# Ordering one late weight split behind the PSUM evacuation in the second layer's seven-product down projection

A Trainium2 kernel in Tile, reviewed for correctness before it was run.

## The reference

~~~python
import math
import jax
import jax.numpy as jnp
from jax import lax
import numpy as np
D_MODEL = 1024
BATCH = 1
SEQ = 512
DEPTH = 2
N_A_LAYERS = DEPTH // 2
N_B_LAYERS = DEPTH - N_A_LAYERS
MEM_LEN = 256
MEM_HEADS = 4
MEM_HEAD_DIM = 64
MEM_W = MEM_HEADS * MEM_HEAD_DIM
MIX_W = D_MODEL
MAIN_W = MIX_W - MEM_W
GLA_HEADS = 4
GLA_DV = MAIN_W // GLA_HEADS
GLA_DK = GLA_DV // 2
GLA_RANK = 16
GLA_GATE_NORM = 16.0
GLA_CHUNK = 16
NSA_HEADS = 12
NSA_GROUPS = 4
NSA_HEAD_DIM = MAIN_W // NSA_HEADS
NSA_REP = NSA_HEADS // NSA_GROUPS
CMP_BLOCK = 32
CMP_STRIDE = 16
CMP_HIDDEN = 128
SEL_BLOCK = 64
SEL_TOPK = 16
WINDOW = 512
Q_BLOCK = 64
REL_BUCKETS = 32
REL_MAX_DIST = 128
FFN_DIM = 2816
CONV_WIDTH = 3
EPS = 1e-6
GLA_SIZES = (GLA_HEADS * GLA_DK, GLA_HEADS * GLA_DK, GLA_HEADS * GLA_DV, GLA_HEADS * GLA_DV, GLA_RANK, MEM_W)
GLA_IN = sum(GLA_SIZES)
NSA_SIZES = (NSA_HEADS * NSA_HEAD_DIM, NSA_HEADS * 3, MEM_W)
NSA_IN = sum(NSA_SIZES)
SHARED_KV_W = 6 * NSA_GROUPS * NSA_HEAD_DIM
kernel_name = 'hybrid_gla_nsa_yoco_trunk'
def rmsnorm(x, g):
    xf = x.astype(jnp.float32)
    y = xf * lax.rsqrt(jnp.mean(xf * xf, axis=-1, keepdims=True) + EPS)
    return (y * g.astype(jnp.float32)).astype(x.dtype)
def split_cols(x, sizes):
    out = []
    start = 0
    for n in sizes:
        out.append(x[..., start:start + n])
        start += n
    return out
def rel_bucket(dist):
    dist = jnp.maximum(dist, 0)
    max_exact = REL_BUCKETS // 2
    large = max_exact + (jnp.log(jnp.maximum(dist, 1).astype(jnp.float32) / max_exact)
                         / math.log(REL_MAX_DIST / max_exact) * (REL_BUCKETS - max_exact)).astype(jnp.int32)
    large = jnp.minimum(large, REL_BUCKETS - 1)
    return jnp.where(dist < max_exact, dist, large)
def masked_softmax(s, mask):
    s = jnp.where(mask, s.astype(jnp.float32), -1e30)
    m = jnp.max(s, axis=-1, keepdims=True)
    p = jnp.where(mask, jnp.exp(s - m), 0.0)
    return p / jnp.maximum(jnp.sum(p, axis=-1, keepdims=True), 1e-30)
def gla_mixer(q, k, v, log_a, g_out, out_norm):
    dtype = v.dtype
    B, S = q.shape[0], q.shape[1]
    C = GLA_CHUNK
    N = S // C
    def chunked(t):
        return t.reshape(B, N, C, GLA_HEADS, t.shape[-1]).transpose(0, 3, 1, 2, 4).astype(jnp.float32)
    qc = chunked(q) * GLA_DK ** -0.5
    kc = chunked(k)
    vc = chunked(v)
    b = lax.cumsum(chunked(log_a), axis=3)
    causal = jnp.tril(jnp.ones((C, C), dtype=bool))
    diff = b[..., :, None, :] - b[..., None, :, :]
    decay = jnp.exp(jnp.where(causal[:, :, None], diff, -jnp.inf))
    attn = jnp.einsum('bhnid,bhnjd,bhnijd->bhnij', qc, kc, decay)
    o_intra = jnp.einsum('bhnij,bhnjv->bhniv', attn, vc)
    b_last = b[..., -1:, :]
    q_in = qc * jnp.exp(b)
    k_out = kc * jnp.exp(b_last - b)
    a_last = jnp.exp(b_last[..., 0, :])
    def step(state, inp):
        qi, ki, vi, ai = inp
        o = jnp.einsum('bhcd,bhdv->bhcv', qi, state)
        state = ai[..., None] * state + jnp.einsum('bhcd,bhcv->bhdv', ki, vi)
        return state, o
    xs = (jnp.moveaxis(q_in, 2, 0), jnp.moveaxis(k_out, 2, 0), jnp.moveaxis(vc, 2, 0), jnp.moveaxis(a_last, 2, 0))
    state0 = jnp.zeros((B, GLA_HEADS, GLA_DK, GLA_DV), jnp.float32)
    _, o_inter = lax.scan(step, state0, xs)
    o = o_intra + jnp.moveaxis(o_inter, 0, 2)
    o = o.transpose(0, 2, 3, 1, 4).reshape(B, S, GLA_HEADS, GLA_DV)
    o = rmsnorm(o, out_norm) * jax.nn.silu(g_out.astype(jnp.float32))
    return o.reshape(B, S, GLA_HEADS * GLA_DV).astype(dtype)
def mem_attention(q, mem_kv):
    B, S = q.shape[0], q.shape[1]
    M = mem_kv.shape[1]
    k, v = split_cols(mem_kv, (MEM_W, MEM_W))
    qh = q.reshape(B, S, MEM_HEADS, MEM_HEAD_DIM)
    kh = k.reshape(B, M, MEM_HEADS, MEM_HEAD_DIM)
    vh = v.reshape(B, M, MEM_HEADS, MEM_HEAD_DIM)
    s = jnp.einsum('bshd,bmhd->bhsm', qh, kh).astype(jnp.float32) * MEM_HEAD_DIM ** -0.5
    p = jax.nn.softmax(s, axis=-1)
    o = jnp.einsum('bhsm,bmhd->bshd', p, vh.astype(jnp.float32))
    return o.reshape(B, S, MEM_W).astype(q.dtype)
def shared_kv(h, kv_norm, w_kv, cmp_pos, cmp_w1, cmp_b1, cmp_w2, cmp_b2):
    B, S = h.shape[0], h.shape[1]
    G, Dh = NSA_GROUPS, NSA_HEAD_DIM
    kv = (rmsnorm(h, kv_norm) @ w_kv).reshape(B, S, 6, G, Dh).transpose(2, 0, 3, 1, 4)
    NC = (S - CMP_BLOCK) // CMP_STRIDE + 1
    win = jnp.arange(NC)[:, None] * CMP_STRIDE + jnp.arange(CMP_BLOCK)[None, :]
    def compress(t, j):
        blocks = t[:, :, win] + cmp_pos[j]
        flat = blocks.reshape(B, G, NC, CMP_BLOCK * Dh)
        return jax.nn.silu(flat @ cmp_w1[j] + cmp_b1[j]) @ cmp_w2[j] + cmp_b2[j]
    kc = compress(kv[0], 0)
    vc = compress(kv[1], 1)
    return (kc, vc, kv[2], kv[3], kv[4], kv[5])
def nsa_mixer(q, gates, shared, rel_bias):
    kc, vc, ks, vs, kw, vw = shared
    B, S = q.shape[0], q.shape[1]
    G, R, Dh = NSA_GROUPS, NSA_REP, NSA_HEAD_DIM
    NC = kc.shape[2]
    NSB = S // SEL_BLOCK
    n_sel = min(SEL_TOPK, NSB)
    qg = (q * Dh ** -0.5).reshape(B, S, G, R, Dh).transpose(0, 2, 3, 1, 4)
    gg = gates.reshape(B, S, G, R, 3).transpose(0, 2, 3, 1, 4)
    kb = ks.reshape(B, G, NSB, SEL_BLOCK, Dh)
    vb = vs.reshape(B, G, NSB, SEL_BLOCK, Dh)
    kw_p = jnp.pad(kw, ((0, 0), (0, 0), (WINDOW, 0), (0, 0)))
    vw_p = jnp.pad(vw, ((0, 0), (0, 0), (WINDOW, 0), (0, 0)))
    cmp_start = jnp.arange(NC) * CMP_STRIDE
    cmp_end = cmp_start + CMP_BLOCK - 1
    sel_idx = jnp.arange(NSB)
    sel_start = sel_idx * SEL_BLOCK
    overlap = ((cmp_start[:, None] < sel_start[None, :] + SEL_BLOCK)
               & (cmp_end[:, None] >= sel_start[None, :])).astype(jnp.float32)
    tbl = rel_bias.astype(jnp.float32).reshape(REL_BUCKETS, G, R)
    g_idx = jnp.arange(G)[None, :, None, None]
    def common_bias(dist):
        return tbl[rel_bucket(dist)].transpose(2, 3, 0, 1)
    def group_bias(dist):
        return jnp.moveaxis(tbl[rel_bucket(dist), g_idx], -1, 2)
    def block(c):
        t0 = c * Q_BLOCK
        t = t0 + jnp.arange(Q_BLOCK)
        qb = lax.dynamic_slice_in_dim(qg, t0, Q_BLOCK, axis=3)
        gb = lax.dynamic_slice_in_dim(gg, t0, Q_BLOCK, axis=3)
        d_c = t[:, None] - cmp_end[None, :]
        s_c = jnp.einsum('bgrqd,bgkd->bgrqk', qb, kc).astype(jnp.float32) + common_bias(d_c)
        p_c = masked_softmax(s_c, d_c >= 0)
        o_c = jnp.einsum('bgrqk,bgkd->bgrqd', p_c, vc.astype(jnp.float32))
        imp = jnp.einsum('bgrqk,kj->bgqj', p_c, overlap)
        cur = (t // SEL_BLOCK)[:, None]
        jj = sel_idx[None, :]
        forced = (jj == 0) | (jj == cur) | (jj == cur - 1)
        score = jnp.where(forced, 1e4, jnp.where(jj <= cur, imp, -1.0))
        _, idx = lax.top_k(score, n_sel)
        gather = jax.vmap(jax.vmap(lambda blk, ix: blk[ix]))
        k_sel = gather(kb, idx).reshape(B, G, Q_BLOCK, n_sel * SEL_BLOCK, Dh)
        v_sel = gather(vb, idx).reshape(B, G, Q_BLOCK, n_sel * SEL_BLOCK, Dh)
        pos = (idx[..., None] * SEL_BLOCK + jnp.arange(SEL_BLOCK)).reshape(B, G, Q_BLOCK, n_sel * SEL_BLOCK)
        d_s = t[None, None, :, None] - pos
        s_s = jnp.einsum('bgrqd,bgqkd->bgrqk', qb, k_sel).astype(jnp.float32) + group_bias(d_s)
        p_s = masked_softmax(s_s, (d_s >= 0)[:, :, None])
        o_s = jnp.einsum('bgrqk,bgqkd->bgrqd', p_s, v_sel.astype(jnp.float32))
        kwb = lax.dynamic_slice_in_dim(kw_p, t0, WINDOW + Q_BLOCK, axis=2)
        vwb = lax.dynamic_slice_in_dim(vw_p, t0, WINDOW + Q_BLOCK, axis=2)
        s_pos = t0 - WINDOW + jnp.arange(WINDOW + Q_BLOCK)
        d_w = t[:, None] - s_pos[None, :]
        mask_w = (d_w >= 0) & (d_w < WINDOW) & (s_pos[None, :] >= 0)
        s_w = jnp.einsum('bgrqd,bgkd->bgrqk', qb, kwb).astype(jnp.float32) + common_bias(d_w)
        p_w = masked_softmax(s_w, mask_w)
        o_w = jnp.einsum('bgrqk,bgkd->bgrqd', p_w, vwb.astype(jnp.float32))
        o = gb[..., 0:1] * o_c + gb[..., 1:2] * o_s + gb[..., 2:3] * o_w
        return o.astype(q.dtype)
    out = lax.map(block, jnp.arange(S // Q_BLOCK))
    return out.transpose(1, 0, 4, 2, 3, 5).reshape(B, S, NSA_HEADS * Dh)
def conv_ffn(x, w_up, conv_w, conv_b, w_down):
    S = x.shape[1]
    u = x @ w_up
    u_pad = jnp.pad(u, ((0, 0), (CONV_WIDTH - 1, 0), (0, 0)))
    hc = conv_b
    for j in range(CONV_WIDTH):
        hc = hc + conv_w[j] * u_pad[:, j:j + S]
    a, b = split_cols(hc, (FFN_DIM, FFN_DIM))
    return (jax.nn.silu(a) * b) @ w_down
def setup_inputs(seed: int = 0) -> dict:
    key = jax.random.key(seed)
    ks = jax.random.split(key, 26)
    f32 = jnp.float32
    def nrm(k, shape, scale):
        return jax.random.normal(k, shape, f32) * scale
    def gain(k, shape):
        return 1.0 + 0.02 * jax.random.normal(k, shape, f32)
    res = (2.0 * DEPTH) ** -0.5
    return {
        'x': nrm(ks[0], (BATCH, SEQ, D_MODEL), 1.0),
        'mem': nrm(ks[1], (BATCH, MEM_LEN, D_MODEL), 1.0),
        'norm_mix': gain(ks[2], (DEPTH, D_MODEL)),
        'norm_mem': gain(ks[3], (DEPTH, D_MODEL)),
        'w_mem_kv': nrm(ks[4], (DEPTH, D_MODEL, 2 * MEM_W), D_MODEL ** -0.5),
        'w_out': nrm(ks[5], (DEPTH, MIX_W, D_MODEL), MIX_W ** -0.5 * res),
        'norm_ffn': gain(ks[6], (DEPTH, D_MODEL)),
        'w_up': nrm(ks[7], (DEPTH, D_MODEL, 2 * FFN_DIM), D_MODEL ** -0.5),
        'conv_w': nrm(ks[8], (DEPTH, CONV_WIDTH, 2 * FFN_DIM), CONV_WIDTH ** -0.5),
        'conv_b': nrm(ks[9], (DEPTH, 2 * FFN_DIM), 0.01),
        'w_down': nrm(ks[10], (DEPTH, FFN_DIM, D_MODEL), FFN_DIM ** -0.5 * res),
        'gla_w_in': nrm(ks[11], (N_A_LAYERS, D_MODEL, GLA_IN), D_MODEL ** -0.5),
        'gla_w_gate_up': nrm(ks[12], (N_A_LAYERS, GLA_RANK, GLA_HEADS * GLA_DK), GLA_RANK ** -0.5),
        'gla_b_gate': nrm(ks[13], (N_A_LAYERS, GLA_HEADS * GLA_DK), 0.01),
        'gla_out_norm': gain(ks[14], (N_A_LAYERS, GLA_DV)),
        'nsa_w_in': nrm(ks[15], (N_B_LAYERS, D_MODEL, NSA_IN), D_MODEL ** -0.5),
        'kv_norm': gain(ks[16], (D_MODEL,)),
        'w_kv_shared': nrm(ks[17], (D_MODEL, SHARED_KV_W), D_MODEL ** -0.5),
        'cmp_pos': nrm(ks[18], (2, CMP_BLOCK, NSA_HEAD_DIM), 0.1),
        'cmp_w1': nrm(ks[19], (2, CMP_BLOCK * NSA_HEAD_DIM, CMP_HIDDEN), (CMP_BLOCK * NSA_HEAD_DIM) ** -0.5),
        'cmp_b1': nrm(ks[20], (2, CMP_HIDDEN), 0.01),
        'cmp_w2': nrm(ks[21], (2, CMP_HIDDEN, NSA_HEAD_DIM), CMP_HIDDEN ** -0.5),
        'cmp_b2': nrm(ks[22], (2, NSA_HEAD_DIM), 0.01),
        'rel_bias': nrm(ks[23], (REL_BUCKETS, NSA_HEADS), 0.5),
        'final_norm': gain(ks[24], (D_MODEL,)),
    }
def reference(x, mem, norm_mix, norm_mem, w_mem_kv, w_out, norm_ffn, w_up, conv_w, conv_b, w_down,
              gla_w_in, gla_w_gate_up, gla_b_gate, gla_out_norm, nsa_w_in, kv_norm, w_kv_shared,
              cmp_pos, cmp_w1, cmp_b1, cmp_w2, cmp_b2, rel_bias, final_norm):
    B, S = x.shape[0], x.shape[1]
    h = x
    shared = None
    for i in range(DEPTH):
        if i == N_A_LAYERS:
            shared = shared_kv(h, kv_norm, w_kv_shared, cmp_pos, cmp_w1, cmp_b1, cmp_w2, cmp_b2)
        xn = rmsnorm(h, norm_mix[i])
        mem_kv = rmsnorm(mem, norm_mem[i]) @ w_mem_kv[i]
        if i < N_A_LAYERS:
            q, k, v, g, lr, mq = split_cols(xn @ gla_w_in[i], GLA_SIZES)
            log_a = jax.nn.log_sigmoid((lr @ gla_w_gate_up[i] + gla_b_gate[i]).astype(jnp.float32)) / GLA_GATE_NORM
            main = gla_mixer(q.reshape(B, S, GLA_HEADS, GLA_DK), k.reshape(B, S, GLA_HEADS, GLA_DK),
                             v.reshape(B, S, GLA_HEADS, GLA_DV), log_a.reshape(B, S, GLA_HEADS, GLA_DK),
                             g.reshape(B, S, GLA_HEADS, GLA_DV), gla_out_norm[i])
        else:
            q, gl, mq = split_cols(xn @ nsa_w_in[i - N_A_LAYERS], NSA_SIZES)
            gates = jax.nn.sigmoid(gl.astype(jnp.float32)).reshape(B, S, NSA_HEADS, 3)
            main = nsa_mixer(q.reshape(B, S, NSA_HEADS, NSA_HEAD_DIM), gates, shared, rel_bias)
        mo = mem_attention(mq, mem_kv)
        h = h + jnp.concatenate([main.astype(xn.dtype), mo.astype(xn.dtype)], axis=-1) @ w_out[i]
        h = h + conv_ffn(rmsnorm(h, norm_ffn[i]), w_up[i], conv_w[i], conv_b[i], w_down[i])
    return rmsnorm(h, final_norm)
_drawn_inputs = setup_inputs
def setup_inputs(seed=0):
    import zlib
    import numpy as np
    out = dict(_drawn_inputs(seed))
    spreads = {}
    factors = {'norm_mix': 4.881,
     'norm_mem': 8.0,
     'norm_ffn': 4.812,
     'conv_b': 8.0,
     'gla_b_gate': 8.0,
     'gla_out_norm': 8.0,
     'kv_norm': 8.0,
     'cmp_pos': 15.955,
     'cmp_b1': 183.678,
     'cmp_b2': 200.0,
     'final_norm': 23.285,
     'rel_bias': 3.509}
    for name, (base, spread) in spreads.items():
        noise = np.random.default_rng([zlib.crc32(name.encode()), seed]).standard_normal(out[name].shape)
        drawn = base * np.exp(spread * noise) if base else spread * noise
        out[name] = jnp.asarray(drawn.astype(out[name].dtype))
    for name, factor in factors.items():
        out[name] = (out[name] * factor).astype(out[name].dtype)
    return out
~~~

## The kernel before

This version passed the check below.

Parts that the change does not touch are left out, as marked.

~~~python
import math
from contextlib import ExitStack
import numpy as np
import concourse.bacc as bacc
import concourse.bass as bass
import concourse.tile as tile
from concourse import mybir
from concourse.bass_utils import run_bass_kernel_spmd
from concourse.masks import make_identity
F32 = mybir.dt.float32
FR = mybir.dt.float32r
AF = mybir.ActivationFunctionType
ALU = mybir.AluOpType
AX = mybir.AxisListType
S = 512
D = 1024
KC = 8
MEM = 256
FFN = 2816
NJ = FFN // 128
FAST = (tuple(range(7, NJ, 2)),) * 2
EPS = 1e-6
BIG = 1e30
GLA_H, DK, DV = 4, 96, 192
V_GAIN = 0
V_TAP = 64
V_CMPB1 = V_TAP + 2 * 44 * 4
V_POS = V_CMPB1 + 2
V_CMPB2 = V_POS + 32
V_GON = V_CMPB2 + 1
V_N = V_GON + 6
# ... lines 32 to 97 left out
def pack_vectors(i):
# ... lines 99 to 108 left out
    cols.append(np.tile(i["gla_out_norm"][0], 4).reshape(6, 128).T)
# ... lines 110 to 174 left out
class Trunk:
    def __init__(self, nc, tc, ctx, I, out, W):
        self.nc, self.tc, self.I, self.out, self.W = nc, tc, I, out, W
        P = lambda name, bufs, **kw: ctx.enter_context(tc.tile_pool(name=name, bufs=bufs, **kw))
# ... lines 179 to 202 left out
    def t(self, pool, shape, tag, dt=F32, bufs=None):
        self.n += 1
        kw = {} if bufs is None else {"bufs": bufs}
        return pool.tile(shape, dt, tag=tag, name=f"{tag}_{self.n}", **kw)
# ... lines 207 to 231 left out
    def quarter(self, t, b, c, n=1):
        return t[128 * b:128 * b + 128, 512 * c:512 * (c + n)]
    def copy(self, prev, n=1):
        for b, half in self.copies[:n]:
            ins = self.nc.sync.dma_start(self.quarter(self.qsum, b, 2 * half, 2), self.quarter(self.I["qd"], b, 2 * half, 2))
            self.after(ins, prev)
        del self.copies[:n]
    def pace(self, prev, n=1):
        src, dst, q = self.I["qd"], self.qsum, self.quarter
        for b, stage in self.jobs[:n]:
# ... lines 242 to 244 left out
            self.tc.add_manual_dep(ins.ins, prev.ins.name, mybir.DependencyInfo(mybir.DependencyClass.Sync, mybir.DependencyReason.DATA), reason="order")
# ... lines 246 to 262 left out
    def after(self, ins, prev):
        self.tc.add_manual_dep(ins.ins, prev.ins.name, mybir.DependencyInfo(mybir.DependencyClass.NoSync, mybir.DependencyReason.DATA),
# ... lines 265 to 431 left out
    def mem_kv(self, l, keep, rows=None, late=None, ahead=None, behind=()):
        nc, I = self.nc, self.I
        mK = []
        with ExitStack() as own:
            if rows is None:
                pool = own.enter_context(self.tc.tile_pool(name=f"memp{l}", bufs=2, side="right"))
# ... lines 438 to 457 left out
            for m in range(2):
# ... lines 459 to 461 left out
                for hh in range(2):
                    K = self.t(keep, [128, MEM], f"mK{2 * m + hh}", FR, bufs=1)
# ... lines 464 to 471 left out
    def mem_att(self, qfs, pool, dup, mK, mV, mo, first, fill, act=False, close=None):
        nc = self.nc
        Q, P, PT = {}, {}, {}
# ... lines 475 to 543 left out
    def gla_layer(self):
        nc, I, tc = self.nc, self.I, self.tc
        with ExitStack() as outer:
            pool = outer.enter_context(tc.tile_pool(name="gla", bufs=1))
# ... lines 548 to 569 left out
            with tc.tile_pool(name="glap", bufs=1) as pp:
# ... lines 571 to 649 left out
                with tc.tile_pool(name="memk0", bufs=1, side="right") as mk:
                    mK, mV = self.mem_kv(0, mk)
                    self.early_exp()
                    with tc.tile_pool(name="mema0", bufs=1, side="right") as mp:
# ... lines 654 to 681 left out
            with tc.tile_pool(name="glac", bufs=2) as cp:
# ... lines 683 to 706 left out
                def turn(f, cs, bank="pt"):
# ... lines 708 to 712 left out
                    return nc.vector.scalar_tensor_tensor(out=g, in0=pt[:, :n], scalar=gnh[:, f:f + 1], in1=g, op0=ALU.mult, op1=ALU.mult)
                def parts(f, dst):
                    if main[f] is None:
                        main[f] = (self.t(self.xp, [128, S], "xh", FR), self.t(self.xp, [128, S], "xl", FR))
                    self.split_to(main[f][0][:, dst], main[f][1][:, dst], sgT[f][:, dst])
                def products(c, p, E):
# ... lines 719 to 729 left out
                    L, R = slice(0, 64), slice(64, 128)
# ... lines 731 to 738 left out
                def front(c, h, E):
# ... lines 740 to 747 left out
                    C = Cs[(4 * c + h) % 3]
# ... lines 749 to 753 left out
                    merged[:] = [nc.vector.copy_predicated(C[:, 96:], some[:, 384:], pa[:, 416:448])]
                    nc.scalar.copy(C[:64, :64], C[:64, 64:])
                    nc.scalar.copy(C[:64, 64:], pa[:64, 448:])
                    return C
                def reads(c, h, E, C):
# ... lines 759 to 765 left out
                def turned(h, E, po):
                    tr(po[:, 384:384 + DK], E[:, 8, h % 2, :], self.ident[:DK, :DK])
                    kT = self.t(cp, [128, DK], "kT")
                    nc.scalar.copy(kT, po[:, 384:384 + DK])
                    return kT
                def states(c, h, tot, po, kT):
# ... lines 772 to 778 left out
                def results(c, h, po, ss):
                    vv = v[:, c, DV * h:DV * h + DV]
                    nc.scalar.copy(vv, po[:, :DV])
                    jk = self.t(cp, [128, DV], "jk", bufs=1)
                    nc.scalar.activation(jk, vv, AF.Square, accum_out=ss[:, h:h + 1])
# ... lines 784 to 791 left out
                L, R = slice(0, 256), slice(256, 512)
# ... lines 793 to 823 left out
                for P in range(8):
# ... lines 825 to 836 left out
                    self.pace(laid[0], 2)
                    self.copy(laid[0])
                    for n in range(13 if P < 6 else 9 if nxt else 8):
                        if n in some:
                            turn(*some[n], "sc")
                        if nxt and n == max(some, default=0):
                            tots[nxt] = products(nxt // 2, nxt % 2, Es[nxt])
                            if P:
                                ins = norm((P - 1) // 2, (P - 1) % 2, sums[(P - 1) // 2])
                                self.after(ins, done[0])
                        fill(1)
                    if not nxt:
                        self.after(norm(3, 0, sums[3]), merged[0])
                    po = {h: reads(c, h, Es[P], fr[h % 2]) for h in hs}
                    if c < 3:
# ... lines 852 to 865 left out
                    else:
                        finish()
                        turn(5, (0, 1))
                        for f in range(6):
                            parts(f, L)
                        fill(6)
                for f in range(3):
                    ins = turn(f, (2, 3))
                    parts(f, R)
                fill(24)
                self.after(norm(3, 1, sums[3]), ins)
                for f in range(3, 6):
                    turn(f, (2, 3))
                    parts(f, R)
                for _ in gs:
                    pass
# ... lines 882 to 891 left out
    def w_out(self, l, main, first=0, lead=3, marks=()):
# ... lines 893 to 900 left out
        for m in range(lead):
            ws[m] = self.wget(self.W[f"out{l}"][m])
            for ins, prev in zip((self.split_ins, self.low_ins), marks[m] if marks else ()):
                self.after(ins, prev)
            banks[m] = self.ps("acc" if m < 2 else "sc")
            part(m, (6, 7))
        for m in range(first, 8):
            if m >= lead:
                ws[m] = self.wget(self.W[f"out{l}"][m])
                for ins, prev in zip((self.split_ins, self.low_ins), marks[m] if m < len(marks) else ()):
                    self.after(ins, prev)
                banks[m] = self.ps("acc")
                part(m, (6, 7))
            part(m, range(6))
            if m < 5:
                self.pace(self.move if l else self.low_ins)
            self.copy(self.move)
            self.residual(m, banks[m], 4 + l)
    def conv(self, l, j, half, u, dst, parts=("act", "dve")):
        nc = self.nc
        col = 4 * (22 * half + j)
        tap = lambda i: self.taps[:, col + i:col + i + 1]
        if "act" in parts:
            self.conv_ins = self.act.activation(dst, u, AF.Identity, scale=tap(2), bias=tap(3))
        if "dve" in parts:
            for i in (1, 2):
                self.dve.scalar_tensor_tensor(out=dst[:, i:], in0=u[:, :S - i], scalar=tap(2 - i), in1=dst[:, i:], op0=ALU.mult, op1=ALU.add)
    def up(self, l, pool, rows, us, fill, gate, pe, ahead, space=None, seven=None):
# ... lines 929 to 966 left out
        def pairs(js):
# ... lines 968 to 970 left out
            X = {1: [[t[:, E] for t in self.x[k]] for k in range(4)], 2: [[t[:, E] for t in self.x[k]] for k in range(4, 8)],
# ... lines 972 to 979 left out
            def load():
                if not items:
                    return
                parts = items.pop(0)
                if parts[0] in (0, 1, 2):
                    raws.append((parts[0], ahead[0](parts[0])))
                    return
                n, c = sum(src.shape[-1] for src in parts), 0
                if n < 1024:
                    raw = self.t(pool, [128, S], "half")
                else:
                    raw = self.t(*((pool, [128, 1024], "more", F32, 1) if count[0] % 5 == 4 else (self.wraw, [128, 1024], "wraw")))
                    count[0] += 1
                for src in parts:
                    n = src.shape[-1]
                    nc.sync.dma_start(raw[:, c:c + n], src)
# ... lines 996 to 1012 left out
            def product(n, dst, w, off, first=False):
                for k in range(4):
                    o = slice(off + 128 * k, off + 128 * k + 128)
                    for i, (a, x) in enumerate(((0, 0), (1, 0), (0, 1))):
                        pe(nc.tensor.matmul(dst, w[a][:, o], (X if n < 4 else T)[n][k][x], start=first and k + i == 0, stop=k == 3 and i == 2, skip_group_check=True))
            def step(j, half, u, dst, *parts):
                self.conv(l, j, half, u, dst, parts)
                if "act" in parts:
                    if l or j < js[-1]:
                        self.pace(self.conv_ins, int(l or half or j % 2))
                    if l == 0 and j % 2 and j < js[-1]:
                        self.copy(self.conv_ins)
            def close(j, B, v, hc):
                dve.scalar_tensor_tensor(out=B[:, O], in0=v[:, E], scalar=-1.0, in1=v[:, O], op0=ALU.mult, op1=ALU.subtract)
# ... lines 1027 to 1038 left out
            for j in js:
                p, b = j // 2 - 1, self.upb(l, j + 1)
                hc = columns()
                A, B = (self.ps("acc") for _ in range(2))
# ... lines 1043 to 1069 left out
                A, B = (self.ps("acc") for _ in range(2))
                product(1, A[:, E], wa, 0, True)
                product(5, A[:, O], wa, 512)
                act.copy(v, A)
                product(6, B[:, O], wb[0], 0, True)
                product(7, B[:, E], wb[0], 512)
# ... lines 1076 to 1108 left out
        def back():
# ... lines 1110 to 1115 left out
            def some(prev):
                if turns:
                    ins = nc.gpsimd.dma_start(*turns.pop(0))
                    self.tc.add_manual_dep(ins.ins, prev.ins.name, mybir.DependencyInfo(mybir.DependencyClass.Sync, mybir.DependencyReason.DATA), reason="order")
            return some
        for j in range(NJ):
# ... lines 1122 to 1167 left out
            self.pace(self.conv_ins, 3)
            self.copy(self.conv_ins)
            if fast and j in (fast[0] - 3, fast[0] - 2):
                forms(j - fast[0] + 3)
# ... lines 1172 to 1178 left out
    def ffn_features(self, l):
        nc, tc, T = self.nc, self.tc, NJ // 2
        E, O = slice(0, 256), slice(256, 512)
        L, R = slice(0, 512), slice(512, 1024)
# ... lines 1183 to 1187 left out
        def pe(ins):
            if last:
                tc.add_manual_dep(ins.ins, last[0].ins.name, mybir.DependencyInfo(mybir.DependencyClass.NoSync, mybir.DependencyReason.DATA), reason="order")
# ... lines 1191 to 1197 left out
        def raw(s):
# ... lines 1199 to 1201 left out
            return w
        def parts(s, w=None):
            if s in made:
                return
            made.add(s)
            q, k, n = steps[s]
            w = raw(s) if w is None else w
            wh, wl = (self.t(self.wsp, [128, 1024], t, FR).rearrange("p (k c) -> p k c", k=2)[:, :n] for t in ("wh", "wl"))
            self.split_to(wh, wl, w)
# ... lines 1211 to 1222 left out
        with ExitStack() as stack:
            ap = stack.enter_context(tc.tile_pool(name=f"acts{l}", bufs=1))
# ... lines 1225 to 1229 left out
            pool = stack.enter_context(tc.tile_pool(name=f"up{l}", bufs=2))
# ... lines 1231 to 1244 left out
            def gate(j, a, b, silu=True):
# ... lines 1246 to 1248 left out
                if j < 6:
                    self.bias_rows(*(t.rearrange("p a b -> p (a b)")[:, 1536:] for t in (B22, T4)), j)
                if not odd:
                    self.dve.tensor_tensor(out=a, in0=a, in1=b, op=ALU.mult)
                    even[:] = [a]
# ... lines 1254 to 1267 left out
            def mms(p, qs):
                if not banks:
                    banks.update({5: two("sc"), 7: two("po"), 6: two("pt")})
                for q in qs:
# ... lines 1272 to 1286 left out
            even, toks = [], {}
            back = self.up(l, pool, rows, [us[:, half] for half in range(2)], fill, gate, pe, (raw, parts), ap, (ops, mms))
            N, Q = len(steps), (T + 1) // 2
            x = [None] * KC
# ... lines 1291 to 1298 left out
            def row(m, c):
                if x[m] is None:
                    x[m] = [self.t(self.xp, [128, S], "x" + t, FR) for t in "hl"]
                self.split_to(x[m][0][:, c], x[m][1][:, c], self.h[m][:, c])
# ... lines 1303 to 1308 left out
            for fs in ((0, 1), (2, 3)):
                step(0, fs)
                step(1, fs)
                parts(2 + fs[0] // 2)
            back = back()
            hs = self.hs
            late = []
            for s in range(2, N - 2):
                q = steps[s][0]
                parts(s + 2)
                if s == 2:
                    weights(T - 1)
# ... lines 1321 to 1323 left out
                if s % 2 and 7 <= s < N // 2 + 4:
                    self.copy(last[0])
                if s == 3:
                    mms(T - 1, (6, 7, 5))
                    V, W = [], [self.t(pool, [128, S], "hc0", bufs=3) for _ in range(2)]
                    for i in range(2):
                        nc.scalar.copy(W[i], banks[5][i])
                        add(W[i], banks[7][i], W[i])
                if late:
                    late.pop(0)()
                if s % Q == Q - 1:
                    for f in late:
                        f()
                    if q == 1:
                        V = [self.t(pool, [128, S], t, bufs=n) for t, n in (("hc0", 3), ("hc1", 2))]
                        for i in range(2):
                            nc.scalar.copy(V[i], banks[1][i])
                            sub(V[i], banks[6][i], V[i])
                            sub(W[i], V[i], W[i])
                        late = [lambda m=m, c=c, b=b, f=f: plus(m, c, b, f) for m, c, b, f in
                                ((4, O, W[0], add), (6, O, W[1], add), (4, E, V[0], add), (6, E, V[1], add), (0, O, V[0], sub), (2, O, V[1], sub))]
                    elif q == 4:
                        late = [lambda i=i: plus(4 + 2 * i, E, banks[7][i], sub) for i in range(2)] + [lambda m=m: row(m, L) for m in range(4, 8)]
                    elif q == 3:
                        late = [lambda i=i: (plus(2 * i, O, banks[5][i]), row(2 * i, O), row(2 * i + 1, O)) for i in range(2)]
            for i in range(2):
                for s in range(N - 2, N):
                    step(s, (2 * i, 2 * i + 1))
                plus(2 * i, E, banks[2][i])
                for m in (2 * i, 2 * i + 1):
                    row(m, E)
            self.x = x
    def ffn_seven(self, l):
        nc, tc, T, I = self.nc, self.tc, NJ // 2, self.I
        E, O = slice(0, 256), slice(256, 512)
        L, R = slice(0, 512), slice(512, 1024)
        sub = lambda out, a, b: self.dve.tensor_tensor(out=out, in0=a, in1=b, op=ALU.subtract)
        add = lambda out, a, b: self.dve.tensor_tensor(out=out, in0=a, in1=b, op=ALU.add)
        banks, ops, last = {}, {}, []
        two = lambda tag: [self.ps(tag) for _ in range(2)]
        def pe(ins):
            if last:
                tc.add_manual_dep(ins.ins, last[0].ins.name, mybir.DependencyInfo(mybir.DependencyClass.NoSync, mybir.DependencyReason.DATA), reason="order")
            last[:] = [ins]
        def product(bank, h, lo, bh, bl, first, stop, half=(0, 1), c=slice(0, 512)):
            for i in half:
                ts = slice(128 * i, 128 * i + 128)
                for n, (a, b) in enumerate(((h, bh), (h, bl), (lo, bh))):
                    pe(nc.tensor.matmul(bank[i][:, c], a[:, ts], b[:, c], start=first and n == 0, stop=stop and n == 2, skip_group_check=True))
        V, W, gb, y = [], [], [], []
        ss = self.t(self.small, [128, 24, 2], "yss", bufs=1)
        pre = self.t(self.small, [128, 4], "ypre", bufs=1)
        rc = self.t(self.small, [128, 4], "yrc", bufs=1)
        steps = [(q, k, min(2, T - k)) for q in (1, 3, 4, 2) for k in range(0, T, 2)]
        def stream(q, k, n):
            w = self.t(self.wraw, [128, 1024], "wraw").rearrange("p (k c) -> p k c", k=2)[:, :n]
            nc.sync.dma_start(w, self.strip(self.qsum if q == 4 else self.I["qd"], self.downb(l, k), n, {1: 0, 3: 2, 4: 3, 2: 3}[q]))
            return w
        raw, made = lambda s: stream(*steps[s]), set()
        def parts(s, b=None):
            if s in made:
                return
            made.add(s)
            q, k, n = steps[s]
            b = raw(s) if b is None else b
            bh, bl = (self.t(self.wsp, [128, 1024], t, FR).rearrange("p (k c) -> p k c", k=2)[:, :n] for t in ("wh", "wl"))
            self.split_to(bh, bl, b)
            if q in (1, 2):
                a = [t[:, k:k + n] for t in (A11 if q == 1 else A12)]
            else:
                a = self.t(ap, [128, 4, S], "rows", FR, bufs=2)
                a = [a[:, 2 * i].rearrange("p (k t) -> p k t", k=2)[:, :n] for i in range(2)]
                self.split_to(*a, (S4 if q == 3 else A22)[:, k:k + n])
            ops[s] = *a, bh, bl
        def step(s, half=(0, 1), c=slice(0, 512)):
            q, k, n = steps[s]
            h, lo, bh, bl = ops[s]
            for kk in range(n):
                product(banks[q], h[:, kk], lo[:, kk], bh[:, kk], bl[:, kk], q == 1 and k + kk == 0, k + kk == T - 1, half, c)
        def turn(t, half):
            pt = self.ps("pt")
            for k in range(4):
                pe(nc.tensor.transpose(pt[:, 128 * k:128 * k + 128], self.h[4 * half + k][:, 128 * t:128 * t + 128], self.ident))
            out = y[t][half]
            if t < 2 and half == 0:
                nc.scalar.copy(out, pt)
            else:
                (sub if t > 1 and not half else add)(out, pt, W[t - 2] if t > 1 and half else V[t % 2])
            if t > 1 and half:
                squares(t, 1)
                gained(t)
        def squares(t, half):
            jk = self.t(self.tmp, [128, 512], "rb", bufs=1)
            nc.scalar.activation(jk, y[t][half], AF.Square, accum_out=ss[:, t, half:half + 1])
        def gained(t):
            nc.vector.tensor_tensor(out=y[t][1], in0=y[t][1], in1=gb[1], op=ALU.mult)
        def power(t0, n):
            r = rc[:, t0:t0 + n]
            nc.vector.scalar_tensor_tensor(out=r, in0=ss[:, t0:t0 + n, 0], scalar=1.0 / D, in1=pre[:, t0:t0 + n], op0=ALU.mult, op1=ALU.add)
            nc.gpsimd.tensor_tensor(out=r, in0=r, in1=self.mhalf[:, :n], op=ALU.pow)
        def before(t0, n):
            nc.vector.tensor_scalar(pre[:, t0:t0 + n], ss[:, t0:t0 + n, 1], 1.0 / D, EPS, op0=ALU.mult, op1=ALU.add)
        def put(t, cs=(slice(0, 512),)):
            r = rc[:, t:t + 1]
            rows = self.out[128 * t:128 * t + 128, :]
            for c in cs:
                nc.vector.scalar_tensor_tensor(out=y[t][0][:, c], in0=y[t][0][:, c], scalar=r, in1=gb[0][:, c], op0=ALU.mult, op1=ALU.mult)
                nc.sync.dma_start(rows[:, c], y[t][0][:, c])
            nc.scalar.activation(y[t][1], y[t][1], AF.Copy, scale=r)
            nc.scalar.dma_start(rows[:, R], y[t][1])
        def after(q):
            for i in range(2):
                if q == 1:
                    nc.scalar.copy(V[i], banks[1][i])
                    sub(V[i], banks[6][i], V[i])
                    sub(W[i], V[i], W[i])
                elif q == 3:
                    sub(y[i][1], y[i][1], banks[5][i])
                    squares(i, 1)
                    gained(i)
                elif q == 4:
                    add(y[2 + i][0], banks[7][i], y[2 + i][0])
                    squares(2 + i, 0)
            if q == 3:
                before(0, 2)
            elif q == 4:
                before(2, 2)
                power(2, 2)
                put(2)
                put(3)
        def end(mms, weights, back):
            N, Q = len(steps), (T + 1) // 2
            tile = lambda tag: self.t(self.xp, [128, S], tag)
            gb[:], W[:], V[:] = ([tile(tag) for _ in range(2)] for tag in ("xh", "xl", "xl"))
            for i in range(2):
                nc.scalar.dma_start(gb[i], self.I["fg"][:, S * i:S * i + S].to_broadcast([128, S]))
            banks[1] = banks[2] = two("acc")
            banks[3], banks[4] = banks[5], banks[7]
            turns = [(0, 1), (1, 1), (2, 1), (3, 1), (2, 0), (3, 0), (0, 0), (1, 0)]
            for i in range(2):
                step(0, (i,))
                step(1, (i,))
                parts(2 + i)
            back = back()
            back(last[0])
            for s in range(2, N - 3):
                q = steps[s][0]
                late = s == Q - 1
                b = raw(s + 2) if late else parts(s + 2)
                if s == 2:
                    weights(T - 1)
                step(s)
                if s > 2 or l:
                    back(last[0])
                if s == 3:
                    mms(T - 1, (5, 7))
                    for i in range(2):
                        nc.scalar.copy(W[i], banks[5][i])
                        add(W[i], banks[7][i], W[i])
                    mms(T - 1, (6,))
                    y[:] = [[tile("xl" if t == 0 else "xh") for _ in range(2)] for t in range(4)]
                if s >= Q and turns:
                    turn(*turns.pop(0))
                if s % Q == Q - 1:
                    after(q)
                if late:
                    parts(s + 2, b)
            parts(N - 1)
            cs = [slice(256 * c, 256 * c + 256) for c in range(2)]
            z = [self.t(self.tmp, [128, S], "sq", bufs=2) for _ in range(2)]
            whole, order = slice(0, 512), []
            def dve(ins):
                if order:
                    self.after(ins, order[0])
                order[:] = [ins]
            own = self.ps("po")
            def ending(s):
                q, k, n = steps[s]
                h, lo, bh, bl = ops[s]
                for kk in range(n):
                    for i, (a, b) in enumerate(((h, bh), (h, bl), (lo, bh))):
                        pe(nc.tensor.matmul(own[:, cs[1]], a[:, kk, 128:256], b[:, kk, cs[1]], start=s == N - 3 and kk + i == 0,
                                            stop=k + kk == T - 1 and i == 2))
            def plus(t, c, bank):
                dve(nc.vector.tensor_tensor(out=y[t][0][:, c], in0=bank[:, c], in1=y[t][0][:, c], op=ALU.add))
            def closing(t, c, a, bank=None):
                plus(t, c, banks[2][t] if bank is None else bank)
                jk = self.t(self.tmp, [128, 512], "rb", bufs=1)
                if bank is None:
                    nc.scalar.activation(jk[:, c], y[t][0][:, c], AF.Square, accum_out=a)
                else:
                    dve(nc.vector.tensor_tensor_reduce(out=jk[:, c], in0=y[t][0][:, c], in1=y[t][0][:, c], scale=1.0 / D, scalar=pre[:, 1:2],
                                                       op0=ALU.mult, op1=ALU.add, accum_out=a))
                dve(nc.vector.tensor_tensor(out=z[t][:, c], in0=y[t][0][:, c], in1=gb[0][:, c], op=ALU.mult))
            def factor(t, a, r):
                dve(nc.vector.scalar_tensor_tensor(out=r, in0=a, scalar=1.0 / D, in1=pre[:, t:t + 1], op0=ALU.mult, op1=ALU.add))
            def rooted(t):
                r = rc[:, t:t + 1]
                nc.gpsimd.tensor_tensor(out=r, in0=r, in1=self.mhalf[:, :1], op=ALU.pow)
            def closed(t):
# ... lines 1524 to 1546 left out
        with ExitStack() as stack:
            ap = stack.enter_context(tc.tile_pool(name=f"acts{l}", bufs=1))
# ... lines 1549 to 1554 left out
            with tc.tile_pool(name=f"up{l}", bufs=2) as pool:
# ... lines 1556 to 1569 left out
                def gate(j, a, b, silu=True):
                    p, odd = divmod(j, 2)
                    if silu:
                        self.act.activation(a, a, AF.Silu)
                    if not odd:
                        self.dve.tensor_tensor(out=a, in0=a, in1=b, op=ALU.mult)
                        even[:] = [a]
# ... lines 1577 to 1599 left out
                def mms(p, qs):
                    if not banks:
                        banks.update({5: two("sc"), 7: two("po"), 6: two("pt")})
                    for q in qs:
                        product(banks[q], *toks[p][q], *ops[p][q], p == 0, p == T - 1)
                even, toks = [], {}
                u = [us[:, half] for half in range(2)]
                back = self.up(l, pool, rows, u, fill, gate, pe, (raw, parts), ap, (ops, mms))
                end(mms, weights, back)
    def bias_rows(self, f, g, j):
# ... lines 1610 to 1615 left out
        for k, a, n in spans[4 * j - 8:4 * j - 4] if j > 1 else ():
            ins = nc.scalar.activation(vs[:, 512 + a:512 + a + n], rel[:, k:k + 1].to_broadcast([12, n]), AF.Copy, scale=-1.0)
            self.after(ins, self.conv_ins)
        if j == 1:
            self.after(ins, self.conv_ins)
        if 4 * j - 4 == len(spans):
            self.vecd = self.t(self.dram, [12, 1024], "vecd")
            nc.scalar.dma_start(self.vecd, vs)
    def nsa_layer(self):
        nc, I, tc = self.nc, self.I, self.tc
        GKV, GMIX = 6, 1
        with ExitStack() as outer:
            pool = outer.enter_context(tc.tile_pool(name="nsa", bufs=1))
            self.t(pool, [128, 56], "pad")
            K = [self.t(pool, [128, 2, S], f"K{g}", FR) for g in range(4)]
            V = self.t(pool, [128, 4, 8, 64], "V")
# ... lines 1632 to 1637 left out
            nc.scalar.dma_start(cmask, I["c_cmask"])
            after = self.after
            ms = ExitStack()
            mk = ms.enter_context(tc.tile_pool(name="memk1", bufs=1, side="right"))
            with tc.tile_pool(name="nsap", bufs=2) as pp:
                T = [self.t(pp, [128, 4, S], f"T{j}", bufs=1) for j in range(2)]
# ... lines 1644 to 1697 left out
                def keys():
                    for br, name in enumerate(("ks", "kw")):
                        pk = [self.ps("po" if br else "acc") for _ in range(2)]
                        for k in range(KC):
# ... lines 1702 to 1704 left out
                            for m in range(2):
                                ws = slice(256 * (k % 4) + 128 * m, 256 * (k % 4) + 128 * m + 128)
                                for i, (u, w_) in enumerate(((wh, xh), (wl, xh), (wh, xl))):
                                    ins = nc.tensor.matmul(pk[m], u[:, ws], w_, start=k + i == 0, stop=k == KC - 1 and i == 2)
                                    if (k % 4, m, i) == (2, 0, 0):
                                        self.copy(ins)
                                        self.pace(ins)
                                    if k < KC - 1 or m == 0 or i < 2:
# ... lines 1713 to 1716 left out
                        for m, kf in enumerate(kfs):
                            ins = nc.vector.tensor_tensor(out=kf, in0=pk[m], in1=rb, op=ALU.mult)
                            if br:
                                after(ins, done)
                        if br:
                            yield "out"
# ... lines 1723 to 1728 left out
                def last_product(j, hid):
# ... lines 1730 to 1736 left out
                    else:
# ... lines 1738 to 1740 left out
                        for g in range(4):
                            hh = g // 2
                            r = slice(32 * hh, 32 * hh + 32)
                            for u in range(2):
                                ins = nc.vector.scalar_tensor_tensor(out=vcz[g % 2][64 * u + 32 * hh:64 * u + 32 * hh + 32, u, hh, :],
                                                                     in0=ps[r, 64 * (g % 2):64 * (g % 2) + 64], scalar=0.5, in1=b2[r, :],
                                                                     op0=ALU.mult, op1=ALU.add)
                                after(ins, self.low_ins)
                done = None
                for j in range(2):
# ... lines 1751 to 1756 left out
                    TP = []
                    for i in range(2):
# ... lines 1759 to 1762 left out
                        if j and i:
                            after(ins, done)
                        TP.append(tp.rearrange("p k (g w) -> p k g w", g=4))
                    fill(0 if j else 26)
# ... lines 1767 to 1778 left out
                    b1 = self.vec[:, V_CMPB1 + j:V_CMPB1 + j + 1]
                    after(nc.vector.tensor_scalar_mul(hb, b1, 0.5), clear)
                    th = self.t(pp, [128, 4, 31], "cth", bufs=1)
                    phv = ph[:, :124].rearrange("p (g w) -> p g w", g=4)
# ... lines 1783 to 1786 left out
                    if j == 0:
# ... lines 1788 to 1790 left out
                        mpl = own.enter_context(tc.tile_pool(name="memp1", bufs=2, side="right"))
# ... lines 1792 to 1801 left out
            qp = outer.enter_context(tc.tile_pool(name="nsaq", bufs=1))
# ... lines 1803 to 1805 left out
            def pe(ins):
                if last:
                    after(ins, last[0])
                last[:] = [ins]
            mm = lambda *args, **kw: pe(nc.tensor.matmul(*args, **kw))
            tr = lambda *args: pe(nc.tensor.transpose(*args))
            def project(a):
                wh, wl = self.wget(self.W["nsaq"][a], GMIX)
                if a > 1:
                    after(self.split_ins, self.mem_exp if a == 2 else turned[2 * a - 6])
                if a == 0:
                    tc.add_manual_dep(self.gain_ins.ins, done.ins.name, mybir.DependencyInfo(mybir.DependencyClass.Sync, mybir.DependencyReason.DATA), reason="order")
# ... lines 1818 to 1843 left out
            def scores(s):
                a, qts = steps[s]
                for hh in range(2):
# ... lines 1847 to 1849 left out
                    for j, qt in enumerate(qts):
                        n = 128 * (qt + 1)
                        ts = slice(128 * qt, 128 * qt + 128)
                        P = Ps[a, qt, hh] = self.t(wp, [128, 2, n], f"P{qt}", bufs=2)
                        bias = bass.AP(tensor=st.tensor, offset=st.offset + 383 + n, ap=[st.ap[0], [-1, n]])
                        mn = self.t(self.small, [128, 2], "smn", bufs=6)
                        for brs in ((0, 1),) if qt < 2 else ((0,), (1,)):
# ... lines 1857 to 1863 left out
                            if qt == qts[1] and brs[-1]:
# ... lines 1865 to 1868 left out
                                for i, t in enumerate(qts):
                                    P = Ps[a, t, hh]
                                    nc.gpsimd.tensor_tensor(out=P, in0=P, in1=f[:, i, :].unsqueeze(2).to_broadcast([128, 2, 128 * t + 128]), op=ALU.mult)
                            yield
            def compressed(a):
# ... lines 1874 to 1899 left out
                for u in range(2):
                    tr(pt[:, 128 * u:128 * u + 128], Pc[:, 2 * u:2 * u + 2], self.ident)
                turned[13] = nc.scalar.copy(PcTs[a % 2], pt[:, :256].rearrange("p (u t) -> p u t", u=2))
                yield
            run = lambda g, n=1: [next(g, None) for _ in range(n)]
            PcTs, turned, dropped = [], {}, {}
            with ms:
                wp = outer.enter_context(tc.tile_pool(name="nsaw", bufs=1))
                mp = ms.enter_context(tc.tile_pool(name="mema1", bufs=1, side="right"))
# ... lines 1909 to 1946 left out
            with tc.tile_pool(name="nsac", bufs=2) as cp:
                o = [self.t(cp, [128, S], f"o{a}", bufs=1) for a in range(3)]
                PcTs += [self.t(cp, [128, 2, 128], f"PcT{i}", bufs=1) for i in range(2)]
                def weights_t(s):
                    a, qts = steps[s]
                    for hh in range(2):
                        for qt in qts:
                            n = 128 * (qt + 1)
                            P = Ps.pop((a, qt, hh))
                            PT = PTs[a, qt, hh] = self.t(cp, [128, 2, n], f"PT{qt}")
                            for brs in ((0, 1),) if qt < 2 else ((0,), (1,)):
                                pt = self.ps("acc" if brs == (1,) and s < 8 else "pt")
                                for j, br in enumerate(brs):
                                    for kt in range(qt + 1):
                                        tr(pt[:, n * j + 128 * kt:n * j + 128 * kt + 128], P[:, br, 128 * kt:128 * kt + 128], self.ident)
                                eng = nc.vector.tensor_copy if qt == 1 or qt == 3 and brs[0] else nc.scalar.copy
                                ins = eng(PT[:, brs[0]:brs[-1] + 1, :], pt[:, :n * len(brs)].rearrange("p (b k) -> p b k", b=len(brs)))
                                if qt != 1 and not (qt == 3 and brs[0]):
                                    turned[s] = ins
                                else:
# ... lines 1967 to 1970 left out
                def values(*ss):
# ... lines 1972 to 1975 left out
                    for qt in qts:
                        ts = slice(128 * qt, 128 * qt + 128)
                        T = [PTs.pop((a, qt, hh)) for hh in range(2)]
# ... lines 1979 to 1986 left out
                        if qt == 2:
                            if a < 3:
                                nc.scalar.copy(o[a], po)
                            else:
                                main[a] = self.split(po, self.xp, [128, S], "x")
# ... lines 1992 to 1994 left out
                for s, (a, qts) in enumerate(steps):
# ... lines 1996 to 2002 left out
                    for i in range(6):
# ... lines 2004 to 2013 left out
                        if i == 3:
                            self.copy(last[0], 2 if s in (2, 4) else 1)
                        if a < 5 and i == 1 and qts[0]:
                            run(q, 2)
# ... lines 2018 to 2021 left out
                        if s == 11 and i == 0:
                            main[2] = self.split(o[2], self.xp, [128, S], "x")
                            after(self.high_ins, turned[13])
                            after(self.low_half, turned[12])
                        run(proj, 2)
                        if qts[0] == 0 and i in (0, 5):
# ... lines 2028 to 2042 left out
def build(arrays, index):
    nc = bacc.Bacc("TRN2", target_bir_lowering=False, num_devices=1, dynamic_dma_scratch_size=1024)
    I = {n: nc.dram_tensor(f"in_{n}", a.shape, mybir.dt.from_np(a.dtype), kind="ExternalInput").ap() for n, a in arrays.items()}
    out = nc.dram_tensor("out", (S, D), F32, kind="ExternalOutput").ap()
# ... lines 2047 to 2055 left out
~~~

## The change

In `ffn_seven` the weights of one step are split into high and low parts at the end of the first product's steps, the same moment at which that product's PSUM banks are copied out. The change remembers the last evacuation copy and gives the high half of that split an order-only edge behind it. The copies into `V`, which the following vector subtractions wait for, then come first on the engine, and the split, which is needed only two steps later, fills in behind them. The arithmetic and the buffers stay as they were.

~~~diff
--- before.py
+++ after.py
@@ -1369,9 +1369,9 @@
             for i in half:
                 ts = slice(128 * i, 128 * i + 128)
                 for n, (a, b) in enumerate(((h, bh), (h, bl), (lo, bh))):
                     pe(nc.tensor.matmul(bank[i][:, c], a[:, ts], b[:, c], start=first and n == 0, stop=stop and n == 2, skip_group_check=True))
-        V, W, gb, y = [], [], [], []
+        V, W, gb, y, ends = [], [], [], [], []
         ss = self.t(self.small, [128, 24, 2], "yss", bufs=1)
         pre = self.t(self.small, [128, 4], "ypre", bufs=1)
         rc = self.t(self.small, [128, 4], "yrc", bufs=1)
         steps = [(q, k, min(2, T - k)) for q in (1, 3, 4, 2) for k in range(0, T, 2)]
@@ -1379,16 +1379,18 @@
             w = self.t(self.wraw, [128, 1024], "wraw").rearrange("p (k c) -> p k c", k=2)[:, :n]
             nc.sync.dma_start(w, self.strip(self.qsum if q == 4 else self.I["qd"], self.downb(l, k), n, {1: 0, 3: 2, 4: 3, 2: 3}[q]))
             return w
         raw, made = lambda s: stream(*steps[s]), set()
-        def parts(s, b=None):
+        def parts(s, b=None, prev=None):
             if s in made:
                 return
             made.add(s)
             q, k, n = steps[s]
             b = raw(s) if b is None else b
             bh, bl = (self.t(self.wsp, [128, 1024], t, FR).rearrange("p (k c) -> p k c", k=2)[:, :n] for t in ("wh", "wl"))
             self.split_to(bh, bl, b)
+            if prev is not None:
+                self.after(self.high_ins, prev)
             if q in (1, 2):
                 a = [t[:, k:k + n] for t in (A11 if q == 1 else A12)]
             else:
                 a = self.t(ap, [128, 4, S], "rows", FR, bufs=2)
@@ -1433,9 +1435,9 @@
             nc.scalar.dma_start(rows[:, R], y[t][1])
         def after(q):
             for i in range(2):
                 if q == 1:
-                    nc.scalar.copy(V[i], banks[1][i])
+                    ends[:] = [nc.scalar.copy(V[i], banks[1][i])]
                     sub(V[i], banks[6][i], V[i])
                     sub(W[i], V[i], W[i])
                 elif q == 3:
                     sub(y[i][1], y[i][1], banks[5][i])
@@ -1486,9 +1488,9 @@
                     turn(*turns.pop(0))
                 if s % Q == Q - 1:
                     after(q)
                 if late:
-                    parts(s + 2, b)
+                    parts(s + 2, b, ends[0])
             parts(N - 1)
             cs = [slice(256 * c, 256 * c + 256) for c in range(2)]
             z = [self.t(self.tmp, [128, S], "sq", bufs=2) for _ in range(2)]
             whole, order = slice(0, 512), []
~~~

## The check

The check is the build for the chip, then a run in the instruction-level simulator with its race detector on. The run must end, and the outputs must be finite and agree with the reference within bounds. The ways it can end:

A. it passes
B. a data race: two accesses to the same memory (SBUF, PSUM or DRAM) that nothing orders, a PSUM bank conflict among them
C. a semaphore race: a wait that different increments can meet, or an increment or clear that is not ordered with a wait and can change what the wait sees
D. deadlock or hang: instructions wait on each other for ever, whether the build finds the cycle, the simulator stops, or the run times out
E. NaN or inf turns up in an output or on the way
F. wrong values: finite, but they differ from the reference by more than the check allows
G. a read of memory that was never written or still holds another tile's data, or an access out of bounds
H. the build refuses the kernel: no space, an operand or instruction that the hardware rules do not allow, or a check of the builder such as low-precision accumulation
I. the chip stops the program with an error

## The review, before the run

The change adds one edge and no data movement. What can break is a list index, the identity of the instruction behind `self.high_ins`, or a cycle.

**Trip counts.** `T` = 11, so `Q = (T + 1) // 2` = 6. `steps` has six entries for each of q = 1, 3, 4, 2, so N = 24.
- The loop is `range(2, N - 3)`, and `late = s == Q - 1` holds only at s = 5.
- `steps[5]` is (1, 10, 1), so q = 1. Also 5 % 6 = 5, so `after(q)` runs the q == 1 branch just before `parts(s + 2, b, ends[0])`.
- `ends[:] = [...]` runs for i = 0 and 1, so `ends[0]` is the copy into `V[1]`. The list cannot be empty.

**Is step 7 already made?** The early return on `made` would skip the edge.
- Step indices 0, 1 and 2 may be made ahead in `up`. `parts(2 + i)` covers 2 and 3, and s = 2, 3, 4 cover 4, 5, 6.
- Step 7 is therefore new. Other callers leave `prev` as None, and the positional arguments `s, b` are unchanged.

**Which instruction is ordered.** `self.high_ins` is read directly after `self.split_to(bh, bl, b)`, before the second `split_to` for the `rows` tile, so it should be the write of this step's `wh`.
- The body of `split_to` is not shown. Elsewhere `self.split(...)` is followed by `after(self.high_ins, turned[13])` and `after(self.low_half, turned[12])`, and `turned[13]` is a `nc.scalar.copy`. This fits a ScalarE high half recorded by the common helper.
- If only `split` set the attribute, `high_ins` would be a stale instruction, from the NSA layer or from `up`. An edge from it to a far later copy would close a cycle. This place deserves the least trust.

**Direction.** `after(ins, prev)` passes `ins.ins` first and `prev.ins.name` second, as in `copy`, where a new DMA follows an earlier instruction. Here the split follows the copy, which was traced earlier, so the edge runs forward in code order.

**Cycle through slots.** The `V[1]` copy needs `banks[1][1]` finished by steps 0 to 5 and an `xl` slot.
- Those matmuls use splits 0 to 5. The PE chain through `last` puts nothing of step 7 before step 5.
- `xl` tiles are first written in the order `W`, `V`, `y[0]`. Neither `W` nor `V` waits for step 7.
- The `wh`, `wl` and `wraw` tiles of step 7 come after those of steps 0 to 6 in their tags. Holding `raw(7)` longer delays only `raw(8)` and later.
- `rows` has two slots, for steps 6 and 7. The next tile of that tag is step 8's, which waits for step 6's matmuls.
- The `pt` bank for `turn` at s = 6 is freed by `sub(V[i], banks[6][i], V[i])`, which does not need the split.
- The copy does not depend on the split by any of these paths.

**Races.** The edge is NoSync and replaces no data dependency: the copy reads `banks[1]` and writes `V[1]`, while the split reads `wraw` and writes `wh`. Tile still tracks `raw` to split, `bh` to the low half, and both to the matmuls. The PSUM read of `banks[1]` against later writes of `banks[2]` in the same banks is tracked as before. No semaphore is written by hand.

**Uninitialised reads, shapes and numerics.** Every access pattern, dtype and start flag is unchanged. Step 7 still covers two k-blocks, and `step(7)` reads `ops[7]`, set after both splits. Values are the same whatever the order.

**Names.** The local `after(q)` and the method `self.after` are distinct, and the new line calls the method. `ends` is bound in the enclosing function before either closure runs, and `ends[:]` needs no nonlocal.

Chances: A 0.88, B 0.02, C 0.01, D 0.05, E 0.00, F 0.01, G 0.01, H 0.02, I 0.00.

Forecast: A

## The result

The version passed the check.

## An earlier try

An earlier version of this change deadlocked:

~~~text
DeadlockException: Deadlock detected!
Tile more_1870_10665 (needed by I-10666, InstDMACopy from kernel.py::995) is waiting for a slot of tag 'more' of pool 'up1' (bufs=1); all of that tag's slots are held by more_1843_10498.
Tile half_1867_10604 (needed by I-10605, InstDMACopy from kernel.py::995) is waiting for a slot of tag 'half' of pool 'up1' (bufs=2); all of that tag's slots are held by half_1839_10489, half_1855_10541.
Tile xh_2103_12470 (needed by I-12476, InstDMACopy from kernel.py::1461) is waiting for a slot of tag 'xh' of pool 'xp' (bufs=8); all of that tag's slots are held by xh_1783_10211, xh_1785_10215, xh_1787_10219, xh_1789_10223, xh_1791_10227, xh_1793_10231, xh_1795_10235, xh_1797_10239.
Tile wraw_1840_10491 (needed by I-10492, InstDMACopy from kernel.py::995) is waiting for a slot of tag 'wraw' of pool 'wraw' (bufs=4); all of that tag's slots are held by wraw_1825_10416, wraw_1836_10482, wraw_1837_10484, wraw_1838_10486.
If the tiles on a line above must be live at the same time, raise bufs= for their tag or give some of them another tag.
  line 2054, in kernel: nc = build(arrays, index)
  line 2049, in build: with tile.TileContext(nc) as tc, ExitStack() as ctx:
~~~

From that version to this one:

~~~diff
--- before.py
+++ after.py
@@ -1383,19 +1383,19 @@
         def parts(s, b=None, prev=None):
             if s in made:
                 return
             made.add(s)
             q, k, n = steps[s]
             b = raw(s) if b is None else b
             bh, bl = (self.t(self.wsp, [128, 1024], t, FR).rearrange("p (k c) -> p k c", k=2)[:, :n] for t in ("wh", "wl"))
             self.split_to(bh, bl, b)
             if prev is not None:
-                self.after(self.split_ins, prev)
+                self.after(self.high_ins, prev)
             if q in (1, 2):
                 a = [t[:, k:k + n] for t in (A11 if q == 1 else A12)]
             else:
                 a = self.t(ap, [128, 4, S], "rows", FR, bufs=2)
                 a = [a[:, 2 * i].rearrange("p (k t) -> p k t", k=2)[:, :n] for i in range(2)]
                 self.split_to(*a, (S4 if q == 3 else A22)[:, k:k + n])
             ops[s] = *a, bh, bl
         def step(s, half=(0, 1), c=slice(0, 512)):
             q, k, n = steps[s]
~~~

## Which parts matter

Each of these was run through the same check:

- the change without its part at lines 1391 to 1391 (from `if q in (1, 2):`) of the kernel before: passed the check

## Why

The change adds no data movement. It adds one NoSync edge: the high half of step 7's split behind the copy into `V[1]`. It holds because that edge runs forward and stands in for no data dependency.

**What the edge is needed for.** The run without the insertion before `if q in (1, 2):` also passed. In this check the edge is therefore not needed for correct values or for freedom from races. It only constrains the order of issue.

**What the edge names.** This is the place where a small slip breaks the build, and the earlier try shows it. That version differed in one attribute:
- It had `self.after(self.split_ins, prev)`, and the build found a deadlock.
- This version has `self.after(self.high_ins, prev)`, and it passed.

So `split_ins`, read after `self.split_to(bh, bl, b)`, most likely named an instruction that the `V[1]` copy itself waits for.

**The deadlock in code order.**
- First come the eight `xh` tiles `xh_1783_10211` to `xh_1797_10239`.
- Next come the loads of `kernel.py::995` in `load` of `up`. The `wraw`, `half` and `more` tiles there wait for slots held by earlier tiles of the same tags, `wraw_1825_10416` among them.
- Later comes `xh_2103_12470`, filled at line 1461. This fits the `gb` load in `end`. It waits for the eight `xh` tiles.
- Later still, trip s = 5 of `end` adds the edge.

The stall thus sits in code that comes well before the edge. A split of step 7 being held back does not explain that, because its `wraw` tile comes after these and it uses no `half`, `more` or `xh` tile. A stale `split_ins` would. `w_out` reads `self.split_ins` right after `self.wget(...)`, so the attribute fits a split that belongs to `wget`.

The cycle that fits is as follows. An early split waits for the `V[1]` copy. The copy waits for the matmuls of steps 0 to 5. Those need `A11` and follow the products of `up` in the chain through `last`. The products need the early split's weights.

**Why `high_ins` closes no cycle.** It is read before the second `split_to` for `rows`, so it fits the `wh` write of step 7. Steps 0 to 5 use their own splits, and nothing of step 7 precedes them on the tensor engine. A stale `high_ins` that the copy depends on would have closed a cycle, and the build found none.

**The list.** `late` is true only at s = 5, where q is 1. `after(q)` fills `ends` just before `parts(s + 2, b, ends[0])` reads it. Calling `parts` before `after(q)` would index an empty list (not run).

**The data.** The copy reads `banks[1]` and writes `V[1]`. The split reads the `wraw` tile and writes `wh`. No flag, slice or dtype changes.

**Not settled.** The body of `split_to` is left out. Which split `split_ins` named, and which engine runs `high_ins`, are inferred. No run shows that the edge alters the schedule or saves time.

## On a chip

No run above measures time, so whether putting the copies first gains anything on a chip is open. The shown code gives no reason for values to change, since the edge is NoSync and the run without it passed too.

## The review in hindsight

The forecast was right. The deciding step was to ask which instruction `self.high_ins` names, and to warn that if the helper did not set it, "An edge from it to a far later copy would close a cycle." The earlier try fits that failure, with `split_ins` in place of `high_ins`.

The count that `late` holds only at s = 5 with q = 1, and that step 7 is not yet made, closed the empty-list and early-return suspicions.

The review's example was conditional: a `high_ins` left "from the NSA layer or from `up`" if only `split` set it. The earlier try's stall shows in the `up1` pool, which fits a `split_ins` left from `up` in the same feed-forward block, so a stale attribute need not come from as far back as the NSA layer. Cautious wording about the unseen body of `split_to` was correct, and the deadlock it warned of is the mechanism that fits the earlier try.

## What to carry to other kernels

When an ordering edge takes its instruction from an attribute that helpers overwrite, check that the helper called just before sets that very attribute. A stale instruction can turn a forward edge into a backward one, and the slot deadlock may then show up far from the edge, in earlier code. For each new order-only edge, trace what the instruction that must come first waits for, slots and engine order included, and make sure the instruction being held back is not among it. Running the same check without the edge tells whether that check's pass rests on it.
